# A change to a kernel

A Trainium2 kernel in raw Bass. Each change is traced through the code before it is run; then its result is given, and at the end why.

## The inputs

From the reference program:

~~~python
D_MODEL = 1024
BATCH = 1
SEQ = 512
DEPTH = 1
LRU_WIDTH = D_MODEL * 5 // 4
LRU_HEADS = 10
LRU_HEAD_DIM = LRU_WIDTH // LRU_HEADS
LRU_C = 8.0
LRU_CONV = 4
POOL_WIDTH = D_MODEL
POOL_WINDOWS = (2, 4, 8, 16)
POOL_GROUPS = len(POOL_WINDOWS)
POOL_GROUP_DIM = POOL_WIDTH // POOL_GROUPS
N_BRANCHES = 2
IN_WIDTH = LRU_WIDTH + POOL_WIDTH + N_BRANCHES * D_MODEL
D_FF = D_MODEL * 11 // 4
FFN_CONV = 3
RMS_EPS = 1e-6
SSM_WIDTH = 512
SSM_GROUP = 16
SSM_GROUPS = SSM_WIDTH // SSM_GROUP
SSM_STATE = 64
ATT_HEADS = 8
ATT_HEAD_DIM = 64
ATT_WIDTH = ATT_HEADS * ATT_HEAD_DIM
KV_LATENT = 128
IDX_HEADS = 4
IDX_HEAD_DIM = 64
TOPK_MAX = 256
Q_BLOCK = 128
FFN_HIDDEN = ((-(-8 * D_MODEL // 3) + 255) // 256) * 256
IN_SIZES = (SSM_WIDTH, ATT_WIDTH, KV_LATENT, IDX_HEADS * IDX_HEAD_DIM, IDX_HEAD_DIM, IDX_HEADS, D_MODEL, D_MODEL)
D_IN = sum(IN_SIZES)
EPS = 1e-6
_drawn_inputs = setup_inputs
def setup_inputs(seed=0):
    out = dict(first_inputs(seed))
    for name, value in second_inputs(seed + 1).items():
        if name != "x":
            out[name + "_2"] = value
    return out
def setup_inputs(seed=0):
    import zlib
    import numpy as np
    out = dict(_drawn_inputs(seed))
    spreads = {}
    factors = {'b_gate': 8.0,
     'ba_f': 8.0,
     'bx_f': 8.0,
     'ba_b': 8.0,
     'bx_b': 8.0,
     'b_pool': 8.0,
     'conv_f_b': 7.528,
     'b_mod_2': 5.779,
     'norm1_g_2': 8.0,
     'ssm_a_re_2': 64.0,
     'ssm_a_im_2': 64.0,
     'ssm_log_dt_2': 64.0,
     'ssm_b_re_2': 64.0,
     'ssm_b_im_2': 64.0,
     'ssm_c_re_2': 64.0,
     'ssm_c_im_2': 64.0,
     'b_ssm_glu_2': 46.898,
     'kv_norm_g_2': 8.0,
     'idx_k_norm_g_2': 8.0,
     'norm2_g_2': 3.892}
    for name, (base, spread) in spreads.items():
        noise = np.random.default_rng([zlib.crc32(name.encode()), seed]).standard_normal(out[name].shape)
        drawn = base * np.exp(spread * noise) if base else spread * noise
        out[name] = jnp.asarray(drawn.astype(out[name].dtype))
    for name, factor in factors.items():
        out[name] = (out[name] * factor).astype(out[name].dtype)
    return out
~~~

## The kernel

This version passes the check below. Parts that the changes do not touch are left out, as marked.

~~~python
from contextlib import ExitStack
import numpy as np
import concourse.bass as bass
from concourse import mybir
F32 = mybir.dt.float32
F32R = mybir.dt.float32r
ALU = mybir.AluOpType
ACT = mybir.ActivationFunctionType
S = 512
UB = 8
NRAW = 4
NHI = 4
# ... lines 13 to 35 left out
SMALL = [("t0", 20), ("t1", 20), ("t2", 20), ("t3", 20), ("half8", 20), ("neg8", 20), ("mag", 16),
         ("pc", 144), ("ps", 144), ("dt", 16), ("ang", 16), ("kk", 16), ("rr", 16), ("lre", 16),
         ("lim", 16), ("den", 16), ("ta", 16), ("tb", 16), ("cre", 16), ("cim", 16),
         ("mod", 48), ("gs1", 8), ("gs2", 8), ("r1", 4), ("r2", 4), ("r", 28), ("wi", 16), ("m8", 8),
         ("need", 1), ("nm", 16), ("rsm", 16), ("lami", 80), ("ckr", 64), ("cki", 64),
         ("mag4", 16), ("sh", 8)]
SOFF = {}
_o = 0
for _n, _c in SMALL:
    SOFF[_n] = _o
    _o += _c
NSML = _o
PARTS = {"p": "pool", "i": "lru_in", "l": "lru", "m": "pmix", "b": "bb", "g": "ga"}
_count = dict.fromkeys(PARTS, 0)
MIX = []
for _c in "pgigigppppmpiliilgpiilmmlipmggmmimmlblbglbilbblbblb":
    MIX.append((PARTS[_c], _count[_c]))
    _count[_c] += 1
FIRST_IN = [("w_in", 0), ("w_in", 10), ("w_in", 1), ("w_in", 11)]
FIRST_UP = [("w_up", 0), ("w_up", 22), ("w_up", 1), ("w_up", 23)]
FIRST_IN_2 = [("w_in_2", 0), ("w_in_2", 1), ("w_in_2", 2), ("w_in_2", 3)]
FIRST_FFN_2 = [("w_ffn_gate_2", 0), ("w_ffn_up_2", 0), ("w_ffn_gate_2", 1), ("w_ffn_up_2", 1)]
SOFTPLUS_AT = 0
EARLY_HEAD = 3
NMB, NMC = 5, 10
SHIFT_UNITS = [*range(133, 137), *range(181, 185)]
def mod_home(u):
    return ("mb", u % NMB) if u < 24 else ("mc", (u - 24) % NMC)
ORDER = (
    "dgsgsggssgsgdggdsgdggdgggsgsgsgsgssddgsggggsggggdgudsgggdsgdggdgugddggdguggdddugugduggugdg"
    "gdgdgddgggdsgggguddgddddggggugdguuduuudduddduuuudduuuddddduuuuauddudddudduuddddagaauaaaaaa"
# ... lines 67 to 72 stand in the diff
          ("t", 2), ("c", 2), ("b", 3), ("o", 1), ("t", 3), ("c", 3), ("o", 2), ("o", 3)]
CONSTS = {2: ("p", 0), 4: ("b", 0), 6: ("c", 0), 8: ("t", 0), 10: ("b", 1), 12: ("c", 1), 14: ("t", 1),
          16: ("b", 2), 18: ("c", 2), 20: ("t", 2), 22: ("b", 3), 23: ("c", 3), 24: ("t", 3)}
TURNS = {6: ("b", 0), 9: ("c", 0), 12: ("b", 1), 15: ("c", 1), 18: ("b", 2), 21: ("c", 2),
         23: ("b", 3), 26: ("c", 3)}
TABS = {"bt": (0, 1024), "tt": (1024, 512), "cs": (1536, 1024), "cp": (2560, 1024)}
class Book:
    def __init__(self):
        self.events, self.gone, self.home, self.before, self.real = {}, {}, {}, {}, False
    def note(self, name, event):
        if self.real:
            assert self.events[name] == event, name
        else:
            assert name not in self.events, name
            self.events[name] = event
    def free(self, name, event):
        if not self.real:
            self.gone.setdefault(name, []).append(event)
    def at(self, *name):
        return self.events[name] if self.real else self.events.get(name, (None, 0))
    def freed(self, *name):
        most = {}
        for b in self.before[name]:
            for sem, n in self.gone[b] if self.real else self.gone.get(b, ()):
                if n > most.get(id(sem), (sem, 0))[1]:
                    most[id(sem)] = (sem, n)
        return list(most.values())
# ... lines 100 to 102 left out
    def tick(self, name=None, *freed):
        self.n += self.by
        if name:
            self.book.note(name, (self.sem, self.n))
        self.release(*freed)
        return self.sem, self.by
# ... lines 109 to 113 left out
    def now(self):
        return self.sem, self.n
class Eng:
    def __init__(self, eng):
        self.eng, self.seen = eng, {}
    def wait_ge(self, *events):
        for sem, value in events:
            if value > self.seen.get(id(sem), 0):
                self.seen[id(sem)] = value
                self.eng.wait_ge(sem, value)
class Counting:
# ... lines 125 to 128 left out
    reciprocal = memset = max = match_replace = tensor_tensor_reduce = done
class Units:
    def __init__(self, depth, made=0):
        self.blocks, self.next, self.depth = 0, made, depth
# ... lines 133 to 144 left out
class Kit:
    def __init__(self, nc, top, x_d, w_d, mod_d, cond_d, vec_d, cst_d, edge_d, ssm_d, uk_d, spill_d,
                 tab_d, xs_d, out_d):
        self.nc = nc
        self.x_d, self.w_d, self.mod_d, self.vec_d, self.cst_d, self.edge_d = (
            x_d, w_d, mod_d, vec_d, cst_d, edge_d)
# ... lines 151 to 155 left out
        self.at, self.freed = book.at, book.freed
        def sig(name, by=1):
            s = Sig(book, top.enter_context(nc.semaphore(name)), by)
            self.sigs.append(s)
            return s
        self.sigs = []
        self.pe_done, self.act_done = sig("pe_done"), sig("act_done")
        self.dve_done, self.pool_done = sig("dve_done"), sig("pool_done")
        self.w_hi, self.w_neg = sig("w_hi"), sig("w_neg")
        self.w_lo = [sig(f"w_lo{i}", 16) for i in range(NLO)]
        self.raw_in = [sig(f"raw_in{i}", 16) for i in range(NRAW)]
        self.mod_in = [sig(f"mod_in{i}", 16) for i in range(NMB + NMC)]
        self.x_out = [sig(f"x_out{i}", 16) for i in range(8)]
        self.x_in = [sig(f"x_in{i}", 16) for i in range(8)]
        self.cond_in = sig("cond_in", 16)
        self.gain_in, self.raw_part = sig("gain_in", 16), sig("raw_part", 16)
        self.vec_in, self.ident_in, self.tri_in, self.edge_in = (
            sig(n, 16) for n in ("vec_in", "ident_in", "tri_in", "edge_in"))
        self.ssm_in, self.uk_in, self.ki_in = (sig(n, 16) for n in ("ssm_in", "uk_in", "ki_in"))
        self.st_in = [sig(f"st_in{i}", 16) for i in range(4)]
        self.tab_out = {n: sig(f"{n}_out", 16) for n in TABS}
        self.tab_in = [sig(f"tab_in{q}", 16) for q in range(4)]
        self.gate_io = [sig(f"gate_io{i}", 16) for i in range(16)]
        self.y_out = [sig(f"y_out{i}", 16) for i in range(2)]
        def sb(name, shape, dt=F32):
            return top.enter_context(nc.sbuf_tensor(name, shape, dt))
        self.banks = [top.enter_context(nc.psum_tensor(f"ps{i}", [128, S], F32))[:, :]
# ... lines 183 to 191 stand in the diff
        self.whi = sb("whi", [128, NHI, UB * 128], F32R)
        self.wlo = sb("wlo", [128, NLO, UB * 128], F32R)
        self.base = (nc.sbuf_base + 31) // 32 * 32
        assert self.base % row == 0
# ... lines 196 to 201 stand in the diff
        return self.vec[:, VOFF[name] + j:VOFF[name] + j + n]
    def sm(self, name, j=0, n=1):
        if name == "lamr":
            return self.lams[:, j:j + n]
        return self.sml[:, SOFF[name] + j:SOFF[name] + j + n]
    def place(self, i, n):
        if (i, n) not in self.made:
            self.made[i, n] = [self.nc.alloc_sbuf_tensor_at(
                f"pl_{k}{i}_{n}", [128, n * S], t, offset=self.base + 4 * S * i)[:, :]
                for k, t in (("f", F32), ("r", F32R))]
        return self.made[i, n]
    def sb(self, *name):
        return self.place(*self.book.home[name])[0]
    def sr(self, *name):
        return self.place(*self.book.home[name])[1]
    def powers(self):
        return self.sb("scp")[:, 0:1280].rearrange("p (c k i n) -> p c k i n", c=2, k=5, i=4)
    def ps(self, *name):
        return self.banks[self.bank[name]]
# ... lines 221 to 226 stand in the diff
        return self.sm("r", 4 * ROOTS.index(3 if n == "g" else n) + t, cols)
def layout(k):
    home, before = k.book.home, k.book.before
    free = [(i, None) for i in range(k.slots)]
    def put(name, i, n, old):
        assert name not in home, name
        home[name] = (i, n)
        before[name] = [o for o in dict.fromkeys(old) if o is not None]
    def take(*name):
        i, old = free.pop(0)
        put(name, i, 1, [old])
    def run(names, n, top=False):
        have = dict(free)
        i = next(i for i in sorted(have, reverse=top) if all(i + j in have for j in range(n)))
        free[:] = [f for f in free if not i <= f[0] < i + n]
        if len(names) == 1:
            put(names[0], i, n, [have[i + j] for j in range(n)])
        else:
            w = n // len(names)
            for j, name in enumerate(names):
                put(name, i + w * j, w, [have[i + w * j + q] for q in range(w)])
    def give(*name):
        i, n = home[name]
        free.extend((i + j, name) for j in range(n))
    def pair(*name):
        take(*name, "hi")
        take(*name, "lo")
# ... lines 254 to 428 left out
    def dsa():
# ... lines 430 to 433 left out
        take("sq", "ki", 0)
        yield
        yield
        give("sq", "ki", 0)
# ... lines 438 to 443 left out
        for t in (3, 2, 1):
# ... lines 445 to 449 left out
            for rnd in (2, 5, 8, 11, 14):
                if t == 3 and rnd == 2:
                    take("ck")
                    take("sq", "ck", 0)
                if t == 3 and rnd == 5:
                    give("sq", "ck", 0)
# ... lines 456 to 460 left out
                if t == 2 and rnd == 2:
                    for i in range(4):
                        take("vt", i)
                    give("ck")
# ... lines 465 to 567 left out
def tensor_engine(k, T):
    at, sb, sr, sm, done = k.at, k.sb, k.sr, k.sm, k.pe_done
    queries = k.queries
    matmul, transpose = T.eng.matmul, T.eng.transpose
    free = [(i, None) for i in range(NBANK)]
    ready = set()
    warm = 0
# ... lines 575 to 578 left out
        k.book.before[tile] = [old] if old else []
# ... lines 580 to 583 left out
    def block(tile, kk, pair, out, start, stop):
# ... lines 585 to 596 left out
        mm = matmul(out, wh, sr(pair, kk, "lo"), start=False, stop=stop)
        if stop or j == UB - 1:
            mm.then_inc(*done.tick(tile if stop else None))
# ... lines 600 to 638 left out
    def sums(norms, m, first=0, last=7):
# ... lines 640 to 642 left out
        for i, n in enumerate(norms):
            T.wait_ge(at("sq", n, m) if m == last and n != 1 else at("sq_part", n, m))
            for t in range(4):
                c = 4 * i + t
                mm = matmul(b[:, c:c + 1], sb("sq", n, m)[:, 128 * t:128 * t + 128], k.ones[:, 0:1],
                            start=m == first and c == 0, stop=m == last and c == 4 * len(norms) - 1)
            mm.then_inc(*done.tick(None, ("sq", n, m)))
# ... lines 650 to 652 left out
    def sums_of(n, rows):
        b = take("sums", n)
        T.wait_ge(at("sq", n, 0))
        for t in range(4):
            mm = matmul(b[:, t:t + 1], sb("sq", n, 0)[0:rows, 128 * t:128 * t + 128],
                        k.ones[0:rows, 0:1], start=True, stop=True)
        mm.then_inc(*done.tick(("sums", n), ("sq", n, 0)))
        give("sums", n)
    def shift_cols(i):
        b = take("shift_cols", i)
        T.wait_ge(at("shift_sum", i))
        for n in range(4):
            mm = matmul(b[:, n:n + 1], sb("shift", i)[:, 128 * n:128 * n + 128], k.ones[:, 0:1],
                        start=n == 0, stop=n == 3)
        mm.then_inc(*done.tick(("shift_cols", i), ("shift", i)))
        give("shift_cols", i)
    def sums_once(*norms):
        b = take("sums", norms[0])
        for i, n in enumerate(norms):
            T.wait_ge(at("sq_part", n, 0))
            for t in range(4):
                mm = matmul(b[:, 4 * i + t:4 * i + t + 1], sb("sq", n, 0)[:, 128 * t:128 * t + 128],
                            k.ones[:, 0:1], start=i == t == 0, stop=(i, t) == (len(norms) - 1, 3))
            mm.then_inc(*done.tick(("sums", norms[0]) if n == norms[-1] else None, ("sq", n, 0)))
        give("sums", norms[0])
    def keep_warm(*widths):
        nonlocal warm
        warm += 1
        b = take("warm", warm)
        for w in widths:
            mm = matmul(b[:, 0:w], k.ident, k.vec[:, 0:w], start=True, stop=True)
        mm.then_inc(*done.tick(None, ("warm", warm)))
        give("warm", warm)
    def keep_warm_by_ones(n):
        nonlocal warm
# ... lines 688 to 695 stand in the diff
        T.wait_ge(at("inv_rms2") if n == 3 else at("inv_rms", 3 if n == "g" else n))
# ... lines 697 to 704 stand in the diff
    keep_warm_by_ones(17)
    first(FIRST_IN, "v1", {(3, 1): lambda: sums([1], 0, last=4), (4, 2): lambda: sums([1], 4, last=4),
                           (5, 0): lambda: to_rows(1)})
    done.release(*[("v1", m, h) for m in range(8) for h in ("hi", "lo")])
    for kind, i in MIX:
        if kind == "ga":
            tile("w_in", 18 + i, range(8), "h1")
        elif kind == "pool":
            tile("w_in", 10 + i, range(8), "h1")
        elif kind == "lru_in":
            tile("w_in", i, range(8), "h1")
        elif kind == "lru":
            for n in ("wa_f", "wa_b", "wx_f", "wx_b"):
                tile(n, i, [i], "xp")
            done.release(("xp", i, "hi"), ("xp", i, "lo"))
        elif kind == "pmix":
            g = i // 2
            tile("w_pool", i, [2 * g, 2 * g + 1], "pooled")
            if i % 2:
                done.release(*[("pooled", q, h) for q in (i - 1, i) for h in ("hi", "lo")])
        else:
            tile("w_in", 26 + i, range(8), "h1")
            tile("p_b", i, range(8), "yb")
    done.release(*[("yb", t, h) for t in range(8) for h in ("hi", "lo")])
    for m in range(8):
        if m == 7:
            tile("w_in", 25, range(8), "h1")
# ... lines 732 to 739 left out
    def turn_b(q):
        for c in range(2):
            b = take("s5_turn", c, q)
            T.wait_ge(at("s5_b", q))
            for i in range(4):
                mm = transpose(b[:, 128 * i:128 * i + 128],
                               sb("sbp")[:, 512 * c + 128 * i:512 * c + 128 * i + 128], k.ident)
            mm.then_inc(*done.tick(("s5_turn", c, q)))
            give("s5_turn", c, q)
    def taps(q):
# ... lines 750 to 752 left out
        for c in range(2):
            for i in range(4):
                mm = matmul(b[32 * i:32 * i + 32, 0:128].rearrange("p (k n) -> p k n", n=32),
                            sb("sbp")[:, 512 * c + 128 * i + 3:512 * c + 128 * i + 128:TAPS],
                            cp[:, c, 0:TAPS, i], start=c == 0, stop=c == 1, tile_position=(0, 32 * i))
        mm.then_inc(*done.tick(("s5_taps", q)))
# ... lines 759 to 784 left out
    def s5():
        take("mags")
        for step, q in PLACES:
            if step == "b":
                for c in range(2):
                    b = take("bu", c, q)
                    T.wait_ge(at("bt", q), at("st", q))
                    for i in range(4):
                        cols = slice(128 * i, 128 * i + 128)
                        mm = matmul(b[:, cols],
                                    sb("bt", q)[:, 512 * c + 128 * i:512 * c + 128 * i + 128],
                                    sb("st", q)[:, cols], start=True, stop=True)
                    mm.then_inc(*done.tick(("bu", c, q), *([("bt", q)] if c else [])))
                    give("bu", c, q)
            elif step == "o":
# ... lines 800 to 804 left out
                               sb("tt", q)[:, 128 * i + 32 * n:128 * i + 32 * n + 32],
# ... lines 806 to 808 left out
                for c, state in ((0, "q1"), (1, "q3")):
                    T.wait_ge(at("state", c, q))
                    for n in range(TAPS):
                        for i in range(4):
                            mm = matmul(
# ... lines 814 to 818 left out
                mm.then_inc(*done.tick(("s5_y", q), ("q1", q), ("q3", q), ("tt", q), ("cp", q),
# ... lines 820 to 823 left out
    def dsa():
# ... lines 825 to 831 left out
        for t in range(4):
            mm = transpose(b[:, 128 * t:128 * t + 128], sb("kw")[:, 128 * t:128 * t + 128], k.ident)
        mm.then_inc(*done.tick(("kw_turn",)))
        give("kw_turn")
        yield
        sums_of("ki", 64)
        yield
        yield
        to_rows("ki")
        yield
        yield
        for t in (3, 2, 1):
            kmax = 128 * (t + 1)
            for hh in range(4):
                rows = slice(64 * (hh % 2), 64 * (hh % 2) + 64)
                b = take("rel_ps", t, hh)
                T.wait_ge(at("qi", hh // 2), at("ki"), at("ki_2"))
# ... lines 849 to 852 left out
            for rnd in (2, 5, 8, 11, 14):
                if t == 3 and rnd == 2:
                    tile("w_in_2", 8, range(8), "u")
                elif t == 3 and rnd == 5:
                    sums_of("ck", 128)
                    yield
                    yield
                    to_rows("ck")
                elif t == 3 and rnd == 8:
                    for i in range(4):
                        b = take("k_ps", i)
                        T.wait_ge(at("ck"), at("uk"))
                        matmul(b, k.uk[:, 0, 128 * i:128 * i + 128], sb("ck"), start=True,
                               stop=True).then_inc(*done.tick(("k_ps", i)))
                        give("k_ps", i)
                elif t == 2 and rnd == 2:
                    for q in range(4):
                        b = take("v_ps", q)
                        matmul(b, sb("ck")[:, 128 * q:128 * q + 128], k.uk[:, 1, :], start=True,
                               stop=True).then_inc(*done.tick(("v_ps", q)))
                        give("v_ps", q)
                    done.release(("ck",), ("uk",))
# ... lines 875 to 893 left out
        for hp in range(4):
            yield from scores(hp)
            for hh in (2 * hp, 2 * hp + 1):
                for q in range(4):
                    b = take("p_turn", hh, q)
                    for t in range(q, 4):
                        T.wait_ge(at("p_part", hh, t))
                        mm = transpose(b[:, 128 * t:128 * t + 128],
                                       queries("fs", hh, t=t)[:, 128 * q:128 * q + 128], k.ident)
                    mm.then_inc(*done.tick(("p_turn", hh, q)))
# ... lines 904 to 907 left out
            for q in range(4):
                for h, hh in enumerate((2 * hp, 2 * hp + 1)):
                    T.wait_ge(at("pt", hh, q), at("vt", q))
                    mm = matmul(b[64 * h:64 * h + 64, 128 * q:S],
                                sb("vt", q)[:, 64 * hh:64 * hh + 64], sb("pt", hh, q)[:, 128 * q:S],
                                start=q == 0, stop=q == 3, tile_position=(0, 64 * h))
            mm.then_inc(*done.tick(("att_ps", hp)))
# ... lines 915 to 968 left out
    def sums_others(h):
        b = take("sums", 6, h)
        T.wait_ge(at("sq_part", 6, 0))
        for i in range(2):
            t = 2 * h + i
            mm = matmul(b[:, i:i + 1], sb("sq", 6, 0)[:, 128 * t:128 * t + 128], k.ones[:, 0:1],
                        start=i == 0, stop=False)
        mm.then_inc(*done.tick(None, ("sq", 6, 0)))
    def sums_last(h):
        b = k.ps("sums", 6, h)
        T.wait_ge(at("sq", 6, 7, h))
        for i in range(2):
            t = 2 * h + i
            mm = matmul(b[:, i:i + 1], sb("sq", 6, 7)[:, 128 * t:128 * t + 128], k.ones[:, 0:1],
                        start=False, stop=i == 1)
        mm.then_inc(*done.tick(("sums", 6, h), ("sq", 6, 7)))
        give("sums", 6, h)
    def half_rows(h, copy=0):
        b = take("rows", 6, h, copy)
        T.wait_ge(at("inv_rms", 6, h))
        for i in range(2):
            mm = matmul(b[:, 128 * i:128 * i + 128],
                        k.factor(6, 2 * h + i).broadcast_to([128, 128]), k.ident, start=True, stop=True)
        mm.then_inc(*done.tick(("rows", 6, h, copy)))
        give("rows", 6, h, copy)
    def last_tile(between):
        begin = len(k.plan)
        for h in range(2):
            cols = slice(256 * h, 256 * h + 256)
            out = take("last", h)
            for kk in range(22):
# ... lines 1000 to 1006 left out
                hi, lo = sr("act2", kk, "hi")[:, cols], sr("act2", kk, "lo")[:, cols]
                matmul(out[:, 0:256], wh, hi, start=kk == 0, stop=False)
                matmul(out[:, 0:256], wl, hi, start=False, stop=False)
                mm = matmul(out[:, 0:256], wh, lo, start=False, stop=kk == 21)
                if kk == 21:
                    mm.then_inc(*done.tick(("last", h)))
# ... lines 1013 to 1023 left out
def scalar_engine(k, A):
    at, sb, sr, ps, freed, vc, sm, done = k.at, k.sb, k.sr, k.ps, k.freed, k.vc, k.sm, k.act_done
    queries = k.queries
    act = A.eng.activation
# ... lines 1028 to 1043 left out
    def square(n, m, src, made, scale=1.0, last=False):
        if last:
            A.eng.preload_act_table(ACT.Sqrt)
        A.wait_ge(at(*made), *freed("sq", n, m))
        act(sb("sq", n, m), src, ACT.Square, scale=scale).then_inc(*done.tick(("sq", n, m)))
    def root(n, width):
        A.wait_ge(at("sums", n))
        act(sm("r", 4 * ROOTS.index(n), 4), ps("sums", n)[:, 0:4], ACT.Sqrt, bias=EPS,
            scale=1.0 / width).then_inc(*done.tick(("root", n), ("sums", n)))
    def rounded(pair, m, src, made):
        A.wait_ge(at(*made), *freed(pair, m, "hi"))
        act(sr(pair, m, "hi"), src, ACT.Copy).then_inc(*done.tick((pair, m, "hi")))
    def factorless(pair, m, src, made, gain, *gained):
        A.wait_ge(at(*made), at(*gained), *freed(pair, m, "hi"))
# ... lines 1058 to 1069 left out
            act(sr(pair, m, "hi"), sb("nf", n, m), ACT.Identity if shift else ACT.Copy,
                **({"bias": shift(m)} if shift else {})).then_inc(*done.tick((pair, m, "hi")))
# ... lines 1072 to 1075 left out
    A.eng.dma_start(k.vec[:, 0:8], k.vec_d[:, 0:8]).then_inc(*k.gain_in.tick(("gain",)))
    A.eng.dma_start(k.raw[:, 0, 0:512], k.w_d[0][:, 0:512]).then_inc(*k.raw_part.tick(("raw_part",)))
    A.eng.dma_start(sb("x0", 1), k.x_d[1]).then_inc(*k.x_in[1].tick(("x0", 1)))
    A.eng.dma_start(k.raw[:, 1, :], k.w_d[1]).then_inc(*k.raw_in[1].tick(("raw", 1)))
    A.eng.preload_act_table(ACT.Sqrt)
# ... lines 1081 to 1110 left out
    A.eng.preload_act_table(ACT.Exp)
# ... lines 1112 to 1119 left out
    for kind, i in MIX:
# ... lines 1121 to 1135 left out
        elif kind == "lru":
# ... lines 1137 to 1158 left out
            A.eng.preload_act_table(ACT.Exp)
# ... lines 1160 to 1232 left out
    for m in range(8):
        weights(22)
        if m == 7:
            A.eng.preload_act_table(ACT.Sqrt)
# ... lines 1237 to 1246 left out
    act(sm("r2", 0, 4), sm("r2", 0, 4), ACT.Sqrt, bias=EPS * EPS, scale=1.0 / 1024).then_inc(
# ... lines 1248 to 1268 left out
    def proj(tile, w, scale=1.0, made=None):
        weights(8)
        A.wait_ge(at("w_in_2", w), *freed(*tile))
        act(sb(*tile), ps("w_in_2", w), ACT.Copy, scale=scale).then_inc(
            *done.tick(made or tile, ("w_in_2", w)))
    def dsa():
# ... lines 1275 to 1278 left out
        square("ki", 0, sb("kw"), ("kw",))
# ... lines 1280 to 1285 left out
        root("ki", 64)
# ... lines 1287 to 1289 left out
        A.wait_ge(at("ki"), at("wi"), at("kw_turn"))
        A.eng.dma_start(sb("kw")[64:128], sb("kw")[0:64]).then_inc(*k.ki_in.tick(("ki_2",)))
        yield
        for t in (3, 2, 1):
# ... lines 1294 to 1299 left out
            for rnd in (2, 5, 8, 11, 14):
                if t == 3 and rnd == 2:
                    proj(("ck",), 8, made=("ck_in",))
                    square("ck", 0, sb("ck"), ("ck_in",))
                elif t == 3 and rnd == 5:
                    root("ck", 128)
# ... lines 1306 to 1337 left out
    def gates():
        for g in range(16):
# ... lines 1340 to 1347 left out
            A.eng.dma_start(k.spill_d[g], sb("gate", g)).then_inc(
# ... lines 1349 to 1380 left out
    for m in range(8):
# ... lines 1382 to 1385 left out
        if m == 5:
            A.eng.preload_act_table(ACT.Sqrt)
# ... lines 1388 to 1415 left out
    A.eng.preload_act_table(ACT.Sqrt)
    for h in range(2):
        cols = slice(256 * h, 256 * h + 256)
        A.wait_ge(at("x", 6, 7, h), *freed("sq", 6, 7))
        act(sb("sq", 6, 7)[:, cols], sb("xz", 7)[:, cols], ACT.Square).then_inc(
            *done.tick(("sq", 6, 7, h)))
        A.wait_ge(at("sums", 6, h))
        act(k.factor(6, 2 * h, 2), ps("sums", 6, h)[:, 0:2], ACT.Sqrt, bias=EPS,
            scale=1.0 / 1024).then_inc(*done.tick(("root", 6, h), ("sums", 6, h)))
    A.wait_ge(at("rows", 6, 1, 1), *freed("row", 6))
    act(sb("row", 6)[:, 256:512], ps("rows", 6, 1, 1)[:, 0:256], ACT.Copy).then_inc(
        *done.tick(("row", 6)))
    for m in (0, 7):
        A.wait_ge(at("x", 7, m, 1))
        A.eng.dma_start(k.out_d[m][:, 256:512], sb("xz", m)[:, 256:512]).then_inc(
            *k.y_out[1].tick(("y", m)))
def vector_engine(k, V):
    at, sb, sr, ps, freed, vc, sm, done = k.at, k.sb, k.sr, k.ps, k.freed, k.vc, k.sm, k.dve_done
    queries = k.queries
    tt, ts, stt = V.eng.tensor_tensor, V.eng.tensor_scalar, V.eng.scalar_tensor_tensor
    scan, copy, memset = V.eng.tensor_tensor_scan, V.eng.tensor_copy, V.eng.memset
    reciprocal = V.eng.reciprocal
    def add_square(n, m, last=7):
        if 0 < m <= last:
            V.wait_ge(at("sq", n, m), at("sq", n, 0), done.now())
            tt(sb("sq", n, 0), sb("sq", n, 0), sb("sq", n, m), ALU.add).then_inc(
                *done.tick(("sq_part", n, 0) if m == last else None, ("sq", n, m)))
# ... lines 1443 to 1452 stand in the diff
            *done.tick((pair, m, "lo"), *freed_by))
    def halves(pair, m, src, *freed_by):
        V.wait_ge(done.now(), *freed(pair, m, "hi"))
        copy(sr(pair, m, "hi"), src).then_inc(*done.tick((pair, m, "hi")))
        rest(pair, m, src, *freed_by)
    def normed(n, pair, xname, made, gain, shift=None, between={}):
        def factored(m):
            V.wait_ge(at("row", n), at(*made, m), *freed("nf", n, m))
            stt(sb("nf", n, m), sb(xname, m), gain(m), sb("row", n), ALU.mult,
                ALU.mult).then_inc(*done.tick(("nf", n, m)))
        factored(0)
        for m in range(8):
            if m < 7:
                factored(m + 1)
            if shift:
                V.wait_ge(at(pair, m, "hi"), *freed(pair, m, "lo"))
                stt(sr(pair, m, "lo"), sb("nf", n, m), shift(m), sr(pair, m, "hi").bitcast(F32),
                    ALU.add, ALU.subtract).then_inc(*done.tick((pair, m, "lo"), ("nf", n, m)))
            else:
# ... lines 1472 to 1478 stand in the diff
            tt(sb("sq", 1, m), sb("sq", 1, m), sb("sq", 1, q), ALU.add).then_inc(
                *done.tick(("sq_part", 1, m) if q % 4 == 3 else None, ("sq", 1, q)))
    def gained_rest(m):
        V.wait_ge(at("x0", m), at("gain"), at("v1", m, "hi"))
        stt(sr("v1", m, "lo"), sb("x0", m), vc("g_mix", m), sr("v1", m, "hi").bitcast(F32),
            ALU.mult, ALU.subtract).then_inc(*done.tick(("v1", m, "lo")))
    def remainder(u, cols, raw, hi, lo):
        V.wait_ge(at(*raw), at(*hi))
        tt(k.wlo[:, u, cols], k.raw[:, u, cols], k.whi[:, u, cols].bitcast(F32),
           ALU.subtract).then_inc(*done.tick(lo))
    gained_rest(0)
    square(1, 0, sb("x0", 0), ("x0", 0))
    remainder(0, slice(0, 512), ("raw_part",), ("w_hi_part",), ("w_lo_part",))
    remainder(0, slice(512, 1024), ("raw", 0), ("w_hi", 0), ("w_lo", 0))
    square(1, 1, sb("x0", 1), ("x0", 1))
    gained_rest(1)
    gained_rest(2)
    square(1, 2, sb("x0", 2), ("x0", 2))
    remainder(1, slice(0, 1024), ("raw", 1), ("w_hi", 1), ("w_lo", 1))
    gained_rest(3)
    add_squares(0, 1, 2)
# ... lines 1500 to 1505 stand in the diff
    gained_rest(6)
    gained_rest(7)
    inverse(1)
    def gained_by_factor(m):
        V.wait_ge(at("rows", 1), at("x0", m), *freed("nf", 1, m))
        stt(sb("nf", 1, m), sb("x0", m), vc("g_mix", m), ps("rows", 1), ALU.mult, ALU.mult).then_inc(
            *done.tick(("nf", 1, m)))
    for m in range(8):
        gained_by_factor(m)
        if m:
            rest("h1", m - 1, sb("nf", 1, m - 1), ("nf", 1, m - 1))
    rest("h1", 7, sb("nf", 1, 7), ("nf", 1, 7))
    done.release(*[("x0", m) for m in range(8)])
    V.wait_ge(at("row", 1))
    for _, j in FIRST_IN:
        V.wait_ge(at("w_in", j))
        tt(ps("w_in", j), ps("w_in", j), sb("row", 1), ALU.mult).then_inc(
            *done.tick(("in_scaled", j), *([("rows", 1), ("row", 1)] if j == 11 else [])))
    lam = vc("lam_f", 0, 20)
    t0, t1, t2, t3 = (sm(f"t{i}", 0, 20) for i in range(4))
    V.wait_ge(at("vec"), at("tri"))
    ts(t0, lam, -1.0, None, ALU.mult).then_inc(*done.tick())
    V.wait_ge(done.now())
    tt(t0, t0, lam, ALU.min).then_inc(*done.tick(("lam_min",)))
    for b, n in (("b_gate", 16), ("ba_f", 40)):
        ts(vc(b, 0, n), vc(b, 0, n), 0.5, None, ALU.mult).then_inc(
            *done.tick(("half_bias",) if b == "ba_f" else None))
    def softplus():
# ... lines 1534 to 1536 left out
        reciprocal(t2, t2).then_inc(*done.tick())
# ... lines 1538 to 1589 left out
    def pool(t):
# ... lines 1591 to 1610 left out
        stt(prev[:, 0:S], prev[:, 0:S], 1.0 / w, f0[:, h:h + S], ALU.mult, ALU.subtract).then_inc(
# ... lines 1612 to 1635 left out
    def bc(ap, n):
        return ap.unsqueeze(2).broadcast_to([128, 16, n])
    def constants():
# ... lines 1639 to 1683 left out
        reciprocal(den, den).then_inc(*done.tick())
        for out, x1, y1, x2, y2, op in ((cre, lre, are, lim, aim, ALU.add),
                                        (cim, lim, are, lre, aim, ALU.subtract)):
# ... lines 1687 to 1695 left out
        for l in range(8):
# ... lines 1697 to 1700 left out
            tt(pc[l + 1], ta, tb, ALU.subtract).then_inc(*done.tick())
# ... lines 1702 to 1707 left out
    def powers():
# ... lines 1709 to 1717 left out
        for p, q in ((2, 1), (4, 2)):
# ... lines 1719 to 1723 left out
            tt(r[p], r[p], ta, ALU.subtract).then_inc(*done.tick())
# ... lines 1725 to 1730 left out
        tt(r[3], r[3], ta, ALU.subtract).then_inc(*done.tick())
# ... lines 1732 to 1737 left out
        for out, a, b, op in ((ckr, cre, cim, ALU.add), (cki, cim, cre, ALU.subtract)):
# ... lines 1739 to 1752 left out
        for l in range(5):
# ... lines 1754 to 1760 left out
            tt(ctab[:, :, hi], ctab[:, :, hi], tv[:, :, 0:n], ALU.subtract).then_inc(*done.tick())
# ... lines 1762 to 1765 left out
    def inputs(q):
# ... lines 1767 to 1769 left out
        bre, bim = (k.ssm_b[:, c, 4 * q:4 * q + 4, :].unsqueeze(2).broadcast_to([128, 4, TAPS, 32])
                    for c in range(2))
        cr, ci = (a[:, 4 * q:4 * q + 4, :].unsqueeze(3).broadcast_to([128, 4, TAPS, 32])
# ... lines 1773 to 1780 left out
        tt(re, re, tmp, ALU.subtract).then_inc(*done.tick())
# ... lines 1782 to 1785 left out
    def outputs(q):
        re, im = (k.powers()[:, c].rearrange("p k i n -> p i k n") for c in range(2))
        tmp = sb("sbt")[:, 0:640].rearrange("p (i k n) -> p i k n", i=4, k=5)
        cre, cim = (k.ssm_c[:, c, 4 * q:4 * q + 4, :].unsqueeze(2).broadcast_to([128, 4, 5, 32])
                    for c in range(2))
        lr, li = (a[:, 4 * q:4 * q + 4, :].unsqueeze(3).broadcast_to([128, 4, 5, 32])
# ... lines 1792 to 1803 left out
        tt(im, im, tmp, ALU.subtract).then_inc(*done.tick(("s5_c", q)))
    def turning(q):
# ... lines 1806 to 1812 left out
        for c, tab in enumerate((ctab, stab)):
            copy(tab[:, :, 0:32], sb("trig")[:, 512 * c + 128 * q:512 * c + 128 * q + 128].rearrange(
                "p (i n) -> p i n", i=4)).then_inc(*done.tick())
        for l in (5, 6):
            n = 1 << l
            lo, hi = slice(0, n), slice(n, 2 * n)
            c, i = (sm(p, 16 * (l + 2) + 4 * q, 4).unsqueeze(2).broadcast_to([128, 4, n])
# ... lines 1820 to 1826 left out
            tt(ctab[:, :, hi], ctab[:, :, hi], tv[:, :, 0:n], ALU.subtract).then_inc(*done.tick())
# ... lines 1828 to 1840 left out
    def mod_step(n=1):
        nonlocal steps
        for u in range(steps, steps + n):
# ... lines 1844 to 1847 left out
            V.eng.tensor_tensor_reduce(r, r, sb(*c), 1.0, 0.0, ALU.mult, ALU.add,
# ... lines 1849 to 1886 left out
    def factorless_rest(m, pair="v2", xname="x", made=2, gain=None):
        V.wait_ge(at("x", made, m), at(pair, m, "hi"), *freed(pair, m, "lo"))
        stt(sr(pair, m, "lo"), sb(xname, m), vc("g_ffn", m) if gain is None else gain,
            sr(pair, m, "hi").bitcast(F32), ALU.mult, ALU.subtract).then_inc(
# ... lines 1891 to 1919 left out
    def subtracted(u):
# ... lines 1921 to 1923 left out
        tt(k.wlo[:, u % NLO, :], k.raw[:, u % NRAW, :], k.whi[:, u % NHI, :].bitcast(F32),
           ALU.subtract).then_inc(*done.tick(("w_lo", u)))
# ... lines 1926 to 1950 left out
                subtracted(u)
    for m in range(8):
        if m == 7:
            factorless_rest(6, "v3", "xw", 3, sm("gs1", 6))
        weights(22)
        V.wait_ge(at("w_down", m), at("x_back", m))
        tt(sb("xw", m), sb("xw", m), ps("w_down", m), ALU.add).then_inc(
            *done.tick(("x", 3, m), ("w_down", m)))
        if m == 7:
            square(3, 7, sb("xw", 7), ("x", 3, 7))
            factorless_rest(7, "v3", "xw", 3, sm("gs1", 7))
            add_square(3, 7)
            add_square("g", 7)
        else:
            add_square("g", m)
            add_square(3, m)
        for q in {5: (0, 1, 2, 3), 6: (4, 5)}.get(m, ()):
            factorless_rest(q, "v3", "xw", 3, sm("gs1", q))
        if m in (5, 6):
            shift_part(0, 2 * m - 10)
            shift_part(0, 2 * m - 9)
        s5_constants(22 + m)
        if m == 2:
            done.release(("ssm_b",), ("ssm_c",), ("trig",), ("sbt",))
    r2, b = k.factor(3, 0, 4), ps("sums", 3)
    V.wait_ge(at("sums", 3))
    ts(r2, b[:, 0:4], EPS, None, ALU.mult).then_inc(*done.tick())
# ... lines 1978 to 1984 stand in the diff
        V.wait_ge(at("row", 3))
        scaled(3, ("w_in_2", j), ("in_2_scaled", j), j == 3)
    V.wait_ge(at("gain1"))
    normed(3, "u", "xw", ("x", 3), lambda m: sm("gs1", m), lambda m: sm("mod", m),
           {1: lambda: input_scaled(0), 3: lambda: input_scaled(1), 5: lambda: input_scaled(2),
            7: lambda: input_scaled(3)})
    weights(16)
    for m in range(8):
        V.wait_ge(at("rows", "g"), at("x", 3, m))
        stt(sb("xw", m), sb("xw", m), vc("g_final", m), ps("rows", "g"), ALU.mult,
            ALU.mult).then_inc(*done.tick(("x", 4, m), *([("rows", "g")] if m == 7 else [])))
    def s5():
        for step, q in PLACES:
            q1, q2, q3, q4 = (sb(f"q{i}", q) for i in (1, 2, 3, 4))
            tc, tn = sb("cs", q)[:, 0:S], sb("cs", q)[:, S:2 * S]
            if step == "t":
                re, im = ps("bu", 0, q), ps("bu", 1, q)
                V.wait_ge(at("bu", 0, q), at("cs", q), *freed("q1", q))
                tt(q1, re, tc, ALU.mult).then_inc(*done.tick())
                V.wait_ge(at("bu", 1, q), *freed("q2", q))
                tt(q2, im, tn, ALU.mult).then_inc(*done.tick(("turn_re", q)))
                V.wait_ge(*freed("q3", q))
                tt(q3, im, tc, ALU.mult).then_inc(*done.tick(None, ("bu", 1, q)))
                V.wait_ge(*freed("q4", q))
                tt(q4, re, tn, ALU.mult).then_inc(*done.tick(("turn_im", q), ("bu", 0, q)))
            elif step == "c":
                for turned, z, last in (("turned_re", q1, "scan_re"), ("turned_im", q3, "scan_im")):
                    V.wait_ge(at(turned, q), at("mags_in"))
                    for i in range(4):
                        cols = slice(128 * i, 128 * i + 128)
                        mag = ps("mags")[:, 4 * q + i:4 * q + i + 1].broadcast_to([128, 128])
                        scan(z[:, cols], mag, z[:, cols], 0.0, ALU.mult, ALU.add).then_inc(
# ... lines 2017 to 2030 left out
    def dsa():
# ... lines 2032 to 2035 left out
        inverse("ki")
        yield
        V.wait_ge(at("rows", "ki"), at("kw_turn"))
        stt(sb("kw")[0:64], sb("kw")[0:64], vc("idx_k_norm_g_2")[0:64], ps("rows", "ki")[0:64],
            ALU.mult, ALU.mult).then_inc(*done.tick(("ki",), ("rows", "ki")))
# ... lines 2041 to 2044 left out
        ts(queries("masks", t=0), k.tri, -3.3e-9, None, ALU.mult).then_inc(*done.tick(("mask", 0)))
        for t in (3, 2, 1):
# ... lines 2047 to 2058 left out
            tt(scr[:, kmax - 128:kmax], scr[:, kmax - 128:kmax], k.tri, ALU.add).then_inc(
# ... lines 2060 to 2062 left out
            for rnd in range(16):
                V.wait_ge(done.now())
                V.eng.max(m8, cur).then_inc(*done.tick())
                if rnd < 15:
                    V.wait_ge(done.now())
                    V.eng.match_replace(wk, m8, cur, -3.4e38).then_inc(*done.tick())
                    cur = wk
                if rnd in (2, 5, 8, 11, 14):
                    if t == 3 and rnd == 5:
                        yield
                        inverse("ck")
                        yield
                        V.wait_ge(at("rows", "ck"))
                        stt(sb("ck"), sb("ck"), vc("kv_norm_g_2"), ps("rows", "ck"), ALU.mult,
                            ALU.mult).then_inc(*done.tick(("ck",), ("rows", "ck")))
# ... lines 2078 to 2098 left out
        def scores(hp):
            for t in (3, 2, 1, 0):
                for h, hh in enumerate((2 * hp, 2 * hp + 1)):
# ... lines 2102 to 2104 left out
                    V.eng.tensor_tensor_reduce(
# ... lines 2106 to 2109 left out
        for hp in range(4):
# ... lines 2111 to 2113 left out
            reciprocal(r, r).then_inc(*done.tick(("p_inv", hp)))
# ... lines 2115 to 2206 left out
    for h in range(2):
        cols = slice(256 * h, 256 * h + 256)
        x7, r = sb("xz", 7)[:, cols], k.factor(6, 2 * h, 2)
        V.wait_ge(at("last", h), at("x", 5, 7))
        stt(x7, ps("last", h)[:, 0:256], sm("mod", 47), x7, ALU.mult, ALU.add).then_inc(
            *done.tick(("x", 6, 7, h), ("last", h)))
        V.wait_ge(at("root", 6, h))
        reciprocal(r, r).then_inc(*done.tick(("inv_rms", 6, h)))
        for m in range(2 * h, 8):
            V.wait_ge(at("rows", 6, h, 0), at("x", 6, 7, h) if m == 7 else at("x", 6, m))
            if m < 2:
                V.wait_ge(at("xg", m))
            x = sb("xz", m)[:, cols]
            stt(x, x, vc("final_g_2", m), ps("rows", 6, h, 0)[:, 0:256], ALU.mult,
                ALU.mult).then_inc(*done.tick(("x", 7, m, h)))
def gpsimd_engine(k, P):
    at, sb, sr, freed, done = k.at, k.sb, k.sr, k.freed, k.pool_done
    tt = P.eng.tensor_tensor
    units = Units(NLO, 2)
    def halves(due):
        for u in due:
            if u in BY_VECTOR:
                continue
            P.wait_ge(at("w_neg", u))
            P.eng.dma_start(k.wlo[:, u % NLO, :].bitcast(F32), k.raw[:, u % NRAW, :],
                            accum_op=ALU.add).then_inc(*k.w_lo[u % NLO].tick(("w_lo", u)))
    def weights(n):
        halves(units.due(n))
# ... lines 2235 to 2241 stand in the diff
            weights(16)
        elif kind == "ga" or (kind in ("pool", "lru_in") and i > 1):
            weights(8)
        elif kind == "lru":
            weights(4)
        elif kind == "pmix":
            weights(2)
    weights(70 + 8 + 10 + 64)
    normed()
    weights(8 * 40)
    weights(8 * 22)
    halves(units.ahead())
    weights(32)
    def s5():
        for step, q in PLACES:
            q1, q2, q3, q4 = (sb(f"q{i}", q) for i in (1, 2, 3, 4))
            if step == "t":
                P.wait_ge(at("turn_re", q))
                tt(q1, q1, q2, ALU.add).then_inc(*done.tick(("turned_re", q)))
                P.wait_ge(at("turn_im", q))
                tt(q3, q3, q4, ALU.subtract).then_inc(*done.tick(("turned_im", q)))
            elif step == "c":
                P.wait_ge(at("back_re", q))
                tt(q1, q1, q2, ALU.subtract).then_inc(*done.tick(("state", 0, q), ("q2", q)))
                P.wait_ge(at("back_im", q))
                tt(q3, q3, q4, ALU.add).then_inc(*done.tick(("state", 1, q), ("q4", q)))
            elif step == "o":
                P.wait_ge(at("ys", q, "hi"), *freed("ys", q, "lo"))
                tt(sr("ys", q, "lo"), sb("yg", q), sr("ys", q, "hi").bitcast(F32),
                   ALU.subtract).then_inc(*done.tick(("ys", q, "lo"), ("yg", q)))
# ... lines 2272 to 2299 left out
    def glu():
        for m in range(8):
# ... lines 2302 to 2305 left out
            P.wait_ge(at("glu_out", m), at("sg", m))
# ... lines 2307 to 2319 left out
    cols = slice(256, 512)
    for m in range(2):
        P.wait_ge(at("row", 6), at("xg", m), at("sq", 6, m))
        tt(sb("xz", m)[:, cols], sb("xg", m)[:, cols], sb("row", 6)[:, cols], ALU.mult).then_inc(
            *done.tick(("x", 7, m, 1)))
def sync_engine(k, Q):
    at, sb, sr, freed = k.at, k.sb, k.sr, k.freed
    dma = Q.eng.dma_start
# ... lines 2328 to 2354 left out
    dma(k.tri, k.cst_d[1]).then_inc(*k.tri_in.tick(("tri",)))
# ... lines 2356 to 2380 left out
        of = {"bt": "sbt", "cs": "scs"}
# ... lines 2382 to 2554 left out
def build(nc, *tensors):
    with ExitStack() as top:
# ... lines 2557 to 2562 left out
        for real in (False, True):
# ... lines 2564 to 2566 left out
            def eng(e):
                return Eng(e if real else Counting())
            tensor_engine(k, eng(nc.tensor))
            scalar_engine(k, eng(nc.scalar))
            vector_engine(k, eng(nc.vector))
            gpsimd_engine(k, eng(nc.gpsimd))
            sync_engine(k, eng(nc.sync))
        return k.plan
def lay_out(inputs, plan):
    f = {k: np.asarray(v) for k, v in inputs.items()}
    one = {k: v[0] for k, v in f.items() if k not in ("x", "g_final", "final_g_2", "c_2")}
    ki = np.zeros((1024, 3584), np.float32)
    w = one["w_in_2"]
    ki[:, 0:1408] = w[:, 0:1408]
    ki[:, 1408:1476] = w[:, 1408:1476]
    ki[:, 1536:3584] = w[:, 1476:3524]
# ... lines 2583 to 2585 left out
    mats["w_in_2"] = ki
# ... lines 2587 to 2610 left out
    cst = np.zeros((2, 128, 128), np.float32)
    cst[0] = np.eye(128)
    cst[1] = np.where(np.arange(128)[None, :] <= np.arange(128)[:, None], 0.0, NEG)
    t = np.arange(S)
    edge = np.ones((128, 4, 2, 8), np.float32)
    for g, wd in enumerate((2, 4, 8, 16)):
        lo = np.clip(t - wd // 2, 0, S - 1)
        hi = np.clip(t + wd // 2 - 1, 0, S - 1)
# ... lines 2619 to 2631 left out
    cond = np.broadcast_to(f["c_2"].reshape(1, 1024), (128, 1024))
    x = f["x"][0].T.reshape(8, 128, S)
    arrays = {"x": x, "w": stream, "mod": mod, "cond": cond, "vec": vec, "cst": cst, "edge": edge, "ssm": ssm,
              "uk": uk}
    return {k: np.ascontiguousarray(a) for k, a in arrays.items()}
SHAPES = {"x": (8, 128, S), "w": (NUNIT, 128, UB * 128), "mod": (48, 128, 1024), "cond": (128, 1024),
          "vec": (128, NV), "cst": (2, 128, 128), "edge": (128, 4, 2, 8), "ssm": (128, 4, 16, 32),
# ... lines 2639 to 2655 left out
~~~

## The check

Each version is built for the chip and then run in the instruction-level simulator with its race detector on. The run must end, and the outputs must be finite and agree with the reference within bounds. A version can fail by a data race, a semaphore race, a deadlock, NaN or inf, wrong values, a read of memory that it has not written, or a refusal by the build. The simulator fills memory that was never written with NaN and refuses most reads of bytes that still belong to an earlier tile.

## Change 1, to the kernel above

~~~diff
--- before.py
+++ after.py
@@ -67,6 +67,8 @@
     "auaaaaa"
 )
 ROOTS = [1, 2, 3, "ki", "ck", 5, 6]
+ROWS = [1, 2, 3, "g", "ki", "ck", 5]
+NROWS = 3
 TAPS = 4
 NCH = S // TAPS
 PLACES = [("b", 0), ("t", 0), ("c", 0), ("b", 1), ("t", 1), ("o", 0), ("b", 2), ("c", 1),
@@ -183,9 +185,11 @@
                       for i in range(NBANK)]
         row = 4 * S
         self.vec = sb("vec", [128, NV])
-        self.cst = sb("cst", [128, 3, 128])
+        self.cst = sb("cst", [128, 2, 128])
+        self.ident_r = sb("ident_r", [128, 128], F32R)[:, :]
+        self.ones = sb("ones", [128, 1])[:, :]
         self.lams = sb("lams", [128, 80])
-        self.ident, self.ones, self.tri = (self.cst[:, i, :] for i in range(3))
+        self.ident, self.tri = (self.cst[:, i, :] for i in range(2))
         start = (nc.sbuf_base + 31) // 32 * 32
         sb("gap", [128, -start % row // 4])
         self.raw = sb("raw", [128, NRAW, UB * 128])
@@ -196,6 +200,7 @@
         self.slots = NSLOT
         sb("slots", [128, NSLOT * S])
         self.sml = sb("sml", [128, NSML])
+        self.fac = sb("fac", [128, 2, 4 * NROWS], F32R)
         self.made = {}
         self.bank = {}
     def vc(self, name, j=0, n=1):
@@ -221,6 +226,9 @@
     def queries(self, *name, t):
         i, c = ((1, 384), (2, 0), (1, 0), (0, 0))[t]
         return self.sb(*name, i)[:, c:c + 128 * (t + 1)]
+    def factor_part(self, n, h, t=0, cols=1):
+        c = 4 * (ROWS.index(n) % NROWS) + t
+        return self.fac[:, h, c:c + cols]
     def factor(self, n, t=0, cols=1):
         if n == 3:
             return self.sm("r2", t, cols)
@@ -688,8 +696,9 @@
         warm += 1
         b = take("warm", warm)
         for _ in range(n):
-            mm = matmul(b[:, 0:128], k.ones, k.ones, start=True, stop=True)
-        mm.then_inc(*done.tick(None, ("warm", warm)))
+            mm = matmul(b[:, 0:128], k.ident_r.bitcast(F32), k.ident_r.bitcast(F32), start=True,
+                        stop=True)
+        mm.then_inc(*done.tick(("warmed", warm), ("warm", warm)))
         give("warm", warm)
     def to_rows(n, copy=None):
         b = take("rows", copy or n)
@@ -697,8 +706,10 @@
         if n == 1:
             T.wait_ge(at("ident"))
         for t in range(4):
-            mm = matmul(b[:, 128 * t:128 * t + 128],
-                        k.factor(n, t).broadcast_to([128, 128]), k.ident, start=True, stop=True)
+            for h in range(2):
+                mm = matmul(b[:, 128 * t:128 * t + 128],
+                            k.factor_part(n, h, t).broadcast_to([128, 128]), k.ident_r,
+                            start=h == 0, stop=h == 1)
         mm.then_inc(*done.tick(("rows", copy or n)))
         give("rows", copy or n)
     T.wait_ge(at("ones"))
@@ -1443,10 +1454,17 @@
     def square(n, m, x, made):
         V.wait_ge(at(*made), *freed("sq", n, m))
         tt(sb("sq", n, m), x, x, ALU.mult).then_inc(*done.tick(("sq", n, m)))
+    def factor_parts(n, r, made):
+        hi, lo = (k.factor_part(n, h, 0, 4) for h in range(2))
+        V.wait_ge(done.now())
+        copy(hi, r).then_inc(*done.tick())
+        V.wait_ge(done.now())
+        tt(lo, r, hi.bitcast(F32), ALU.subtract).then_inc(*done.tick(made))
     def inverse(n):
         r = k.factor("g" if n == 3 else n, 0, 4)
         V.wait_ge(at("root", n))
-        reciprocal(r, r).then_inc(*done.tick(("inv_rms", n)))
+        reciprocal(r, r).then_inc(*done.tick())
+        factor_parts("g" if n == 3 else n, r, ("inv_rms", n))
     def rest(pair, m, src, *freed_by):
         V.wait_ge(at(pair, m, "hi"), *freed(pair, m, "lo"))
         tt(sr(pair, m, "lo"), src, sr(pair, m, "hi").bitcast(F32), ALU.subtract).then_inc(
@@ -1472,7 +1490,8 @@
                 rest(pair, m, sb("nf", n, m), ("nf", n, m))
             if m in between:
                 between[m]()
-    memset(k.ones, 1.0).then_inc(*done.tick(("ones",)))
+    memset(k.ones, 1.0).then_inc(*done.tick())
+    memset(k.ident_r, 1.0).then_inc(*done.tick(("ones",)))
     def add_squares(m, *tiles):
         for q in tiles:
             V.wait_ge(at("sq", 1, m), at("sq", 1, q), done.now())
@@ -1500,6 +1519,8 @@
     square(1, 4, sb("x0", 4), ("x0", 4))
     gained_rest(4)
     add_squares(0, 3)
+    V.wait_ge(at("ident_in"), at("warmed", 1))
+    copy(k.ident_r, k.ident).then_inc(*done.tick(("ident",)))
     remainder(2, slice(0, 1024), ("raw", 2), ("w_hi", 2), ("w_lo", 2))
     add_squares(4, 5, 6, 7)
     gained_rest(5)
@@ -1978,7 +1999,8 @@
     V.wait_ge(done.now())
     tt(r2, r2, b[:, 4:8], ALU.add).then_inc(*done.tick(("mean2",), ("sums", 3)))
     V.wait_ge(at("root2"))
-    reciprocal(r2, r2).then_inc(*done.tick(("inv_rms2",)))
+    reciprocal(r2, r2).then_inc(*done.tick())
+    factor_parts(3, r2, ("inv_rms2",))
     inverse(3)
     weights(16)
     def input_scaled(j):
@@ -2235,7 +2257,7 @@
     def normed():
         halves(units.ahead())
         weights(32)
-    P.eng.dma_start(k.ident, k.cst_d[0]).then_inc(*k.ident_in.tick(("ident",)))
+    P.eng.dma_start(k.ident, k.cst_d[0]).then_inc(*k.ident_in.tick(("ident_in",)))
     normed()
     for kind, i in MIX:
         if kind == "bb":
~~~

### Trace

1. The hunks, in order.
   - Constants: `ROWS` (seven names) and `NROWS = 3`.
   - SBUF: `cst` goes from `[128, 3, 128]` to `[128, 2, 128]`. New are `ident_r` (F32R, `[128, 128]`) and `ones` (`[128, 1]`). `self.ident, self.tri` are cst indices 0 and 1.
   - SBUF: `fac`, F32R, `[128, 2, 12]`, after `sml`.
   - `factor_part(n, h, t, cols)`: columns `4 * (ROWS.index(n) % 3) + t` of `fac[:, h]`.
   - `keep_warm_by_ones`: operands become `k.ident_r.bitcast(F32)`, and its tick is named `("warmed", warm)`.
   - `to_rows`: two F32R matmuls per 128-column block instead of one fp32 matmul.
   - VectorE: `factor_parts`, with `inverse` calling it, so `("inv_rms", n)` moves to the last of three ops.
   - VectorE: two memsets, with `("ones",)` on the second.
   - VectorE: `copy(k.ident_r, k.ident)` after waits on `ident_in` and `warmed 1`, carrying `("ident",)`.
   - The n = 3 path calls `factor_parts(3, r2, ("inv_rms2",))`.
   - Pool: the identity DMA's event is renamed `("ident_in",)`.

2. Constant layout. `cst_d` is built with `cst[0] = np.eye(128)` and `cst[1] = np.where(...)`. The DMAs are `dma_start(k.ident, k.cst_d[0])` and `dma(k.tri, k.cst_d[1])`. Both views are `[128, 128]`, and tri at index 1 overlaps nothing, since ones has its own tensor. Every printed read of `k.ones` after the change is `k.ones[:, 0:1]` or `k.ones[0:rows, 0:1]`, inside `[128, 1]`. The one wide read, in `keep_warm_by_ones`, was replaced.

3. Space. Per partition, cst gives back 512 B and ident_r takes 512 B, ones takes 4 B before padding, and fac takes 2·12·4 = 96 B. The `gap` tensor is recomputed from `sbuf_base`, so `assert self.base % row == 0` still has the same construction behind it; a pad could cross a 2 KiB step. `NV`, `NLO` and `NSLOT` are in left-out lines, so the total cannot be formed. Growth is about 100 B apart from that step.

4. Start-up. VectorE issues memset ones, then memset ident_r. Does one wait on the second cover the first? `T.wait_ge(at("ones"))` waits for dve_done at the second tick, and the semaphore reaches that count only when both increments have arrived. `keep_warm_by_ones(17)` then reads ident_r as F32, all 1.0, so no NaN enters PSUM. `warm` becomes 1, and the tick notes `("warmed", 1)`. Shapes are `[128, 128]` by `[128, 128]` into `b[:, 0:128]`, both operands fp32.

5. Is the memset into an F32R view legal? The output is a 4-byte SBUF operand on VectorE at an aligned start. The Trainium skill does not say whether memset takes this dtype. 1.0 has no low mantissa bits to lose, so the bytes are right if it is accepted. Acceptance stays an unproved risk; nothing printed refuses it.

6. Overwriting ident_r. `V.wait_ge(at("ident_in"), at("warmed", 1))` precedes the copy. The write must follow 17 PE reads. The tick sits on the last of them, and the Trainium skill, in "TensorE: Matmul & The Clock Gate", states that MATMULs start and complete in program order. The write over the earlier memset is ordered as well, since PE waited for that memset before it ticked. The copy's source is complete when ident_in has its full 16.

7. Can that wait close a cycle? VectorE now stalls before `remainder(2, ...)`. Warmed 1 needs only `ones`, issued as VectorE's second instruction, and a bank whose `before` is empty at the first take. `ident_in` is Pool's first printed instruction and waits on nothing. PE can then be blocked on V's later work, but its warm-up is already complete. No cycle. In the counting pass `tensor_engine` is traced before `vector_engine`, and in the real pass all events are known.

8. The renamed event. `to_rows(1)` waits `at("ident")`, now the VectorE copy. That copy followed the DMA, so PE's later transposes reading `k.ident` are also ordered behind the DMA. `("ident",)` and `("ident_in",)` are each noted once in printed code, so `assert name not in self.events` holds.

9. `factor_parts` for n = 1. `reciprocal(r, r)` ticks; `V.wait_ge(done.now())`; `copy(hi, r)`; wait again; `tt(lo, r, hi.bitcast(F32), ALU.subtract)` ticks `("inv_rms", 1)`. The VectorE page warns that DRAIN does not make a same-engine read-after-write safe; both dependent reads here have a semaphore wait. Shapes are `[128, 4]` throughout. Hi and lo are written through F32R views, so each is rounded by its producer before PE reads it as F32R.

10. `to_rows(1)`. For t = 0: h = 0 reads fac[:, 0, 0:1] with start, and h = 1 reads fac[:, 1, 0:1] with stop, into columns 0:128. At t = 3 the columns are 384:512 and fac column 3. Does start at t = 1 spoil block 0? By the PSUM page, `first_mm` clears bits over the bank, not data. Block 0's pair is already finished, and block 1's second matmul follows its own start directly, so it adds. Each output is (hi + lo) picked through the identity, close to r to nearly fp32 precision. Both operands are F32R, N = 128, and the output is fp32 in one bank.

11. Names and slots. ROWS indices mod 3: 1→0, 2→1, 3→2, "g"→0, "ki"→1, "ck"→2, 5→0. The n = 3 norms are two: `factor_parts(3, r2, ...)` writes slot 2 and `inverse(3)` writes "g", slot 0. `to_rows` waits on `inv_rms2` for 3 and on `("inv_rms", 3)` for "g", matching the writers. Norm 6 is absent from ROWS, but its printed path is `half_rows`, which still uses `k.factor` and fp32 `k.ident`; its inverse is a direct `reciprocal`. No lookup fails there.

12. Does reusing a slot race with PE's old reads? `factor_parts` has no `freed`. For "g" over 1, VectorE waited `at("rows", 1)` in `gained_by_factor`. For 5 over "g", it waited `at("rows", "g")` in the g_final loop. For "ck" over 3, `V.wait_ge(at("row", 3))` stands before it, and also `at("root", "ck")` follows `sums_of("ck")`, issued on PE long after `to_rows(3)`. For "ki" over 2, `inverse("ki")` waits `root ki`, which waits `sums ki`, a tick on PE's in-order stream after norm 2's rows. The last printed link for norm 2 is indirect, but matmul completion order carries it. The `copy` argument of `to_rows` would add reads only on the same PE stream; no printed caller passes it.

13. The other PE reader of `k.factor`, `half_rows`, waits on `("inv_rms", 6, h)`, which the direct `reciprocal` still ticks. The bank bookkeeping and the release of `("warm", warm)` are kept. No semaphore is added and each keeps its incrementing sources.

14. Weighing. No printed line yields a race, cycle or wrong value. The riskiest new access is the rewrite of ident_r after the warm-up reads, closed by `at("warmed", 1)`; next is fac slot reuse, closed by the PE order behind each root. What remains is a build refusal, from the F32R memset or from unseen space. The forecast is a pass.

Verdict before the run: it passes the check (chance of passing: 75 in 100).

### Result

The version was refused by the build.

~~~text
AssertionError: memset: ap has dtype dt.float32r, which MEMSET cannot write (the compiler back end fails NEFF generation with NCC_IXCG864, an ISA check); memset a float32 bitcast of the access pattern instead, ap.bitcast(dt.float32), which fills it with the constant's float32 bits (a float32r matmul truncates the low 12 mantissa bits of whatever the tile holds)
  line 2673, in kernel: plan = program(nc)
  line 2668, in program: return build(nc, *aps, spill, tab, xs, out)
  line 2593, in build: vector_engine(k, eng(nc.vector))
  line 1494, in vector_engine: memset(k.ident_r, 1.0).then_inc(*done.tick(("ones",)))
~~~

## Trying a fix

Step 5 left this open as an unproved risk: the build refuses `memset(k.ident_r, 1.0)` because `ident_r` is float32r, which MEMSET cannot write. A repair that keeps the memset has to write the same 1.0 bits through a float32 view; the other printed float32r writes are `copy` and `tt`, not memset.

~~~diff
--- before.py
+++ after.py
@@ -1492,5 +1492,5 @@
                 between[m]()
     memset(k.ones, 1.0).then_inc(*done.tick())
-    memset(k.ident_r, 1.0).then_inc(*done.tick(("ones",)))
+    memset(k.ident_r.bitcast(F32), 1.0).then_inc(*done.tick(("ones",)))
     def add_squares(m, *tiles):
         for q in tiles:
~~~

The memset now has a float32 output, as the message asks, and the warm-up reads the tile through the same float32 view. The float32r matmuls read `ident_r` only after the later `copy` has rewritten it. Tick order and space stay as they were; the build had already allocated its tensors before this line. What remains is a second fault hidden behind the refusal, such as a semaphore wait over the reused `fac` columns or a difference in values. Chance of passing: 82 in 100.

The patched version passed the check.

The run confirms that the float32 view cures the refusal for the check, and that no second fault hid behind it there; the patched version was not run on a chip. The order and the whole of the change are kept. The text before the patch says that the other printed float32r writes "are `copy` and `tt`"; `stt(sr("v1", m, "lo"), ...)` and ScalarE's `act(sr(pair, m, "hi"), ...)` write float32r as well.

## Why change 1 failed

The deciding rule comes from the build's message: MEMSET cannot write an access pattern of dtype float32r. Before the change the one printed memset was `memset(k.ones, 1.0)`, with `ones` a slice of `cst`, whose dtype defaults to F32; that protected it. The truncation that the message warns of costs nothing here: 1.0 has a zero mantissa field, and `copy(k.ident_r, k.ident)` rewrites the tile before `to_rows` reads it as F32R.

On a chip. The build refuses this version, so no program exists and nothing reaches a chip.

The trace in hindsight. Step 5 went wrong. It asked the right question of `memset(k.ident_r, 1.0)`, then passed on because the bytes would be right and "nothing printed refuses it"; that closed the step on the absence of a rule. Step 14 named the memset as a possible refusal but ranked a pass above it. The printed code gave a hint: every other printed VectorE write through an F32R view is a `copy`, a `tensor_tensor` or a `scalar_tensor_tensor`, and no other printed memset has an F32R output. The same change takes care to write `k.ident_r.bitcast(F32)` in the warm-up matmul but not in the memset. That should have weighed toward a refusal by the build.

Step 4 called the bytes all 1.0 before legality was settled. The ordering arguments of steps 6 to 12 are borne out as far as the patched version passes the check with those lines unchanged. Step 14's second possible refusal, unseen space, did not occur in the patched version.

To carry over. When a change gives a buffer the dtype F32R, check each instruction that writes it, separately from its bytes: MEMSET cannot write an access pattern of dtype float32r (a float32 bitcast of it passes), while the copies and subtractions of this kernel write F32R directly.
